# A change to a kernel

A Trainium2 kernel in raw Bass. Each change is traced through the code before it is run; then its result is given, and at the end why.

## The inputs

From the reference program:

~~~python
D_MODEL = 1024
BATCH = 1
SEQ = 256
DEPTH = 4
DEC_BATCH = 8
DEC_SEQ = 4
PAST_LEN = 2048
PAGE_SIZE = 128
N_MIXERS = 3
LAYER_MIXER = tuple(i % N_MIXERS for i in range(DEPTH))
N_GDN = LAYER_MIXER.count(0)
N_MLA = LAYER_MIXER.count(1)
N_MLSTM = LAYER_MIXER.count(2)
GDN_HEADS = D_MODEL // 128
GDN_DK = 128
GDN_DV = 128
GDN_CONV = 4
GDN_CHUNK = 64
GDN_QKV = GDN_HEADS * (2 * GDN_DK + GDN_DV)
GDN_Z = GDN_HEADS * GDN_DV
MLA_HEADS = D_MODEL // 128
MLA_NOPE = 128
MLA_ROPE = 64
MLA_V = 128
MLA_Q_RANK = 3 * D_MODEL // 8
MLA_KV_RANK = D_MODEL // 4
MLA_SCALE = (MLA_NOPE + MLA_ROPE) ** -0.5
ROPE_THETA = 10000.0
Q_BLOCK = 128
ML_HEADS = 4
ML_DK = D_MODEL // (2 * ML_HEADS)
ML_DV = D_MODEL // ML_HEADS
ML_CHUNK = 64
ML_QK = ML_HEADS * ML_DK
ML_V = ML_HEADS * ML_DV
D_FF = ((8 * D_MODEL // 3 + 127) // 128) * 128
EPS = 1e-6
kernel_name = 'hybrid_gdn_mla_mlstm_macaron_step'
~~~

The reference program's inputs, by name, type and shape:

~~~text
x_prompt: float32 [1, 256, 1024]
x_sample: float32 [8, 4, 1024]
state_gdn_S: float32 [2, 8, 8, 128, 128]
state_gdn_conv: float32 [2, 8, 3, 3072]
cache_mla_latent: float32 [1, 160, 128, 256]
cache_mla_rope: float32 [1, 160, 128, 64]
state_mlstm_C: float32 [1, 8, 4, 128, 256]
state_mlstm_n: float32 [1, 8, 4, 128]
state_mlstm_m: float32 [1, 8, 4]
page_table: int32 [8, 16]
norm_gains: float32 [4, 6, 1024]
w_ffn_up: float32 [4, 2, 1024, 5632]
w_ffn_down: float32 [4, 2, 2816, 1024]
gdn_w_in: float32 [2, 1024, 4112]
gdn_conv_w: float32 [2, 4, 3072]
gdn_a_log: float32 [2, 8]
gdn_dt_bias: float32 [2, 8]
gdn_norm_w: float32 [2, 128]
gdn_w_out: float32 [2, 1024, 1024]
mla_w_in: float32 [1, 1024, 704]
mla_q_norm: float32 [1, 384]
mla_kv_norm: float32 [1, 256]
mla_w_uq: float32 [1, 384, 1536]
mla_w_ukv: float32 [1, 256, 2048]
mla_w_out: float32 [1, 1024, 1024]
mlstm_w_in: float32 [1, 1024, 3080]
mlstm_i_bias: float32 [1, 4]
mlstm_f_bias: float32 [1, 4]
mlstm_w_out: float32 [1, 1024, 1024]
~~~

## The kernel

This version passes the check below. Parts that the changes do not touch are left out, as marked.

~~~python
from contextlib import ExitStack
import numpy as np
import concourse.bass as bass
from concourse import mybir
F32 = mybir.dt.float32
F32R = mybir.dt.float32r
I32 = mybir.dt.int32
ALU = mybir.AluOpType
ACT = mybir.ActivationFunctionType
AX = mybir.AxisListType
P = 128
D = 1024
KC = D // P
SEQ = 256
NB, NT = 8, 4
# ... lines 16 to 23 left out
CH = 64
HG = 8
# ... lines 26 to 38 left out
def tables():
# ... lines 40 to 89 left out
    base = [("ident", np.eye(P, dtype=np.float32)), ("turn", np.eye(P, CH, dtype=np.float32)), ("ones", np.ones((P, P), np.float32))]
    return {"c_base": pack(base), "c_gdn": pack(gdn), "c_mla": pack(mla), "c_mlstm": pack(mls)}
SIGNALS = {
    "gdn": dict(
        g_tab_in=48, g_conv_in=16, g_conv_out=32, g_s_in0=64, g_s_in1=64, g_s_out0=64, g_s_out1=64, g_sp_out=16,
        g_hist_turned=1, g_tail_turned=6, g_ss=2, g_cols=1, g_zt=2, g_zs=4, g_d=2, g_kq=2, g_t=8, g_s1=2, g_s2=1, g_s3=1, g_s4=1, g_s5=2,
        g_s6=1, g_s7=1, g_x_done=10, g_z_done=10, g_xt_done=10, g_u=4, g_w=4, g_ws=6, g_qs=4, g_su=8, g_ay=4, g_ot=6, g_ssu=16, g_ssu_copied=8, g_ay_copied=2,
# ... lines 97 to 100 left out
        g_s_o=1, g_r=10, g_we=4, g_y=6, g_s=8, g_o=4, g_mq=3, g_f=6, g_o_split=6, g_s_new=8, g_s_odd=8,
# ... lines 102 to 171 left out
def trunk(nc, a, subs):
# ... lines 173 to 194 left out
    def once(eng, name, v):
        eng.wait_ge(sem(name), v + before(name))
    with ctx:
# ... lines 198 to 206 left out
        ident, swapped, ones = base[:, 0:P], base[:, CH:CH + P], base[:, P + CH:2 * P + CH]
# ... lines 208 to 214 left out
        psum = ctx.enter_context(nc.psum_tensor("psum", [P, 8, 512], F32))
# ... lines 216 to 277 left out
        def act_split_half(act, u, part):
            half = slice(H * part, H * part + H)
# ... lines 280 to 291 left out
        def pe_unit(pe, u, outs, hi, lo, start, stop, i=0, ready=None, late=0, leave=None):
# ... lines 293 to 295 left out
            for m, out in enumerate(outs):
                if late and m == 1:
                    pe.wait_ge(ln_done, late)
                c = slice(m * P, min((m + 1) * P, n))
                for k in range(nk):
                    if ready is not None and m == 0:
# ... lines 302 to 306 left out
                if leave is not None and m == 0:
# ... lines 308 to 312 left out
        def act_second(act, n):
            u = second_of(n)
            if u is not None:
                act.wait_ge(raw_in[u % NRAW], 16 * (u // NRAW + 1))
                act.activation(spread(second_hi, u), packed(raw[u % NRAW], u), ACT.Copy).then_inc(second_hi_ready, 1)
        def dve_second(dve, n):
            u = second_of(n)
            if u is not None:
# ... lines 321 to 348 left out
        def pe_filled(pe, u, bank, count, cols=T):
            pe.wait_ge(hi_ready, u + 1)
            buf = w_hi[slot(u)]
            for _ in range(count):
                pe.matmul(psum[:, bank, 0:cols], buf[:, 0:P], buf[:, 256:256 + cols], start=True, stop=True)
# ... lines 354 to 387 left out
        first_half, last_half = slice(0, H), slice(H, KC)
# ... lines 389 to 426 left out
        def act_enter(act, n):
            l, g = subs[n][1], pre_gain(subs[n])
            for k in range(KC):
# ... lines 430 to 435 left out
                elif k in (2, 4):
# ... lines 437 to 508 left out
        def dve_update(dve, n):
            dve.wait_ge(r_ready, 2 * n + 2)
            t = sem("x_term")
            def chunk(i):
                w_ = KC // cuts(n + 1)
                c = slice(w_ * i, w_ * i + w_)
# ... lines 515 to 518 left out
        def pe_out(pe, n, u0, hi, lo, ready, first=0):
# ... lines 520 to 544 left out
        def pe_ffn(pe, n):
            u0, f0 = ubase[n], nffn[n] * PAIRS
            def pair(j, i, jj):
                s = 4 * ((j + 1) % 2)
                if jj is None or jj >= 2:
# ... lines 550 to 604 left out
        def dve_ffn(dve, n):
            u0, f0 = ubase[n], nffn[n] * PAIRS
            def pair(j, i, first=False, second=False):
# ... lines 608 to 623 left out
                sl = slice(2 * j, 2 * j + 2) if isinstance(i, int) else bass.ds(4 * i + 2 * j, 2)
# ... lines 625 to 641 left out
        SP, PE, ACTE, DVE, POOL = {"ffn": sp_ffn}, {"ffn": pe_ffn}, {"ffn": act_ffn}, {"ffn": dve_ffn}, {}
        token_tiles = [(slice(0, P), a["x_prompt"][0, 0:P, :], a["y_prompt"][0, 0:P, :]),
                       (slice(P, 2 * P), a["x_prompt"][0, P:2 * P, :], a["y_prompt"][0, P:2 * P, :]),
                       (slice(SEQ, T), a["x_sample"].rearrange("b t d -> (b t) d"),
# ... lines 646 to 653 left out
        if any(q[0] == "gdn" for q in subs):
# ... lines 655 to 687 left out
            assert w[0] <= mix_words, (w[0], mix_words)
            w[0] = w4
            Vb, Kb, KD = (carve("g_" + q, [P, 2, 2, 4, P]) for q in ("vb", "kb", "kd"))
            assert w[0] <= mix_words, (w[0], mix_words)
            flat_f = fbuf[:].rearrange("p a b t -> p (a b t)")
            chist = flat_f[:, 0:576].rearrange("p (k t) -> p k t", k=3 * HG)
            R = [flat_f[:, 512 * g:512 * g + 512].rearrange("p (q i) -> p q i", q=8) for g in range(2)]
            SSU = [flat_f[:, 512 * q:512 * q + 512] for q in range(2)]
            FT = [flat_f[:, 512 * g:512 * g + P].rearrange("p (h i) -> p h i", h=4) for g in range(2)]
            w[0] = w4 + 2 * 2048
            FT += [carve(f"g_ft{k}", [P, 4, P])[:] for k in range(4)]
            w[0] = w4
            O = carve("g_o", [P, 2, 2, 4, P])
            S, SE = carve("g_s", [P, HG, P]), carve("g_se", [P, HG, P])
            w[0] = w1 + 2048
            Ym = carve("g_ym", [P, 2, NB, P])
            w[0] = w1 + 4096
            junk = carve("g_junk", [P, 8, P])
            karea, varea = HG * T, 2 * HG * T
            WT = nc.alloc_sbuf_tensor_at("g_wt", [P, 2, 2, 8, CH], F32, offset=free_at + 4 * karea)
            U = nc.alloc_sbuf_tensor_at("g_u", [P, 2, 2, 4, P], F32, offset=free_at + 4 * varea)
            KQM = [[nc.alloc_sbuf_tensor_at(f"g_kqm{g}{q}", [P, 4, NB, 2, NS], F32,
                                            offset=split_at + 4 * UNIT * (NSPL * (1 - g) + q)) for q in range(NSPL)] for g in range(2)]
            xspare = [nc.alloc_sbuf_tensor_at(f"g_xn{q}", [P, KC * T], F32, offset=xn_at + 4 * KC * T * q) for q in range(2)]
            flat2 = lambda v: v[:].rearrange("p k t -> p (k t)")
            slots = [flat2(y), flat2(sq), xspare[0][:], xspare[1][:]]
            S0 = [slots[h // 2][:, h % 2 * 1024:h % 2 * 1024 + 1024].rearrange("p (b e) -> p b e", b=NB) for h in range(HG)]
            KDs, RHS, Ys, Os = (v[:, 2048:2304].rearrange("p (g e) -> p g e", g=2) for v in slots)
            q4 = qkv[:].rearrange("p (a h) t -> p a h t", a=3)
        def gt(name):
            o, n, r = table["c_gdn"][name]
            return gtab[0:r, o:o + n]
        rows8 = lambda r: y[0:HG, r, :]
        smp = lambda v: v[..., SEQ:T]
# ... lines 722 to 731 stand in the diff
            gi, u0 = subs[n][2], ubase[n]
            for u in range(u0, u0 + NRAW):
                sp_unit(sp, u)
            once(sp, "unit_used", u0)
            sp.dma_start(gtab[:], a["c_gdn"]).then_inc(sem("g_tab_in"), 16)
            sp.dma_start(gsm[:, 0:1], a["gdn_dt_bias"][gi].rearrange("(h o) -> h o", o=1)).then_inc(sem("g_tab_in"), 16)
            sp.dma_start(gsm[:, 1:2], a["gdn_a_log"][gi].rearrange("(h o) -> h o", o=1)).then_inc(sem("g_tab_in"), 16)
            sp.dma_start(crow[:], a["state_gdn_conv"][gi].rearrange("b j c -> (b j) c")).then_inc(sem("g_conv_in"), 16)
            for u in range(u0 + NRAW, u0 + 17 + 2):
                sp_unit(sp, u)
                if u == u0 + 10:
                    state_in(sp, gi, (2, 3))
            once(sp, "g_trow_ready", 6)
            sp.dma_start(a["gdn_conv_p"][gi, 0], trow[0:3, :]).then_inc(sem("g_conv_out"), 16)
            sp.dma_start(a["gdn_conv_s"][gi].rearrange("b j c -> (b j) c"), trow[3:27, :]).then_inc(sem("g_conv_out"), 16)
            sp.wait_ge(unit_used, u0 + 17)
            state_in(sp, gi, (4,))
            once(sp, "g_x_done", 3)
            state_in(sp, gi, (5,))
            once(sp, "g_xt_done", 2)
            state_in(sp, gi, (6,))
            once(sp, "g_z_done", 4)
            state_in(sp, gi, (7,))
            once(sp, "g_d", 2)
            once(sp, "g_s1", 1)
            once(sp, "g_t", 1)
            state_in(sp, gi, (0,))
            once(sp, "g_t", 2)
            state_in(sp, gi, (1,))
            once(sp, "g_s5", 2)
            for u in range(u0 + 19, u0 + 21):
                sp_unit(sp, u)
            once(sp, "g_conv_out", 32)
            for g in (1, 0):
                for hh in range(4):
                    h = 4 * g + hh
                    once(sp, ("g_s_new", "g_s_odd")[hh % 2], 4 * (1 - g) + 3 + hh // 2)
                    sp.dma_start(a["gdn_S_s"][gi, :, h].rearrange("b d e -> d b e"), S0[h]).then_inc(sem(f"g_s_out{g}"), 16)
            once(sp, "g_s", 8)
# ... lines 771 to 777 left out
        def pool_gdn(pool, n):
            u0 = ubase[n]
            pool.wait_ge(unit_used, u0 + 17)
            for g in (1, 0):
# ... lines 782 to 784 left out
                for b in range(NB):
                    src = q4[:, 0:2, 4 * g:4 * g + 4, SEQ + NT * b:SEQ + NT * b + NT].rearrange("p a h t -> p h a t")
                    last = pool.tensor_copy(kqm[:, :, b, :, NT * b:NT * b + NT], src)
# ... lines 788 to 800 left out
            def added(k):
                g, half, hh = 1 - k // 8, k // 4 % 2, k % 4
                once(pool, "g_ssu_copied", k // 2 + 1)
                v = S0[4 * g + hh][:, 4 * half:4 * half + 4, :]
                pool.tensor_tensor(v, v, SSU[k // 2 % 2].rearrange("q (b e) -> q b e", b=4), ALU.add).then_inc(sem("g_s_odd"), 1)
            for c in range(4):
                if c > 0:
                    added(4 * c + 1)
                if c < 3:
                    once(pool, "g_s", 2 * c + 2)
# ... lines 811 to 822 left out
        def pe_gdn(pe, n):
            gi, u0 = subs[n][2], ubase[n]
            pe_enter(pe, n, [(0, psum[:, m, 0:T], tile(m)) for m in range(2)] + [(1, psum[0:32 + HG, 4, 0:T], slice(0, 32 + HG))])
            once(pe, "g_conv_in", 16)
            for k in range(3 * HG):
                last = pe.transpose(psum[:, 6 + k // 12, (k % 12) * 24:(k % 12) * 24 + 24],
                                    crow[:, k * P:(k + 1) * P], ident[0:24, 0:24])
            last.then_inc(sem("g_hist_turned"), 1)
            for t in range(1, GDN_TURNS):
# ... lines 832 to 837 left out
                elif t == 10:
# ... lines 839 to 844 left out
            tails_turned(pe, 0)
            products(pe, 1)
            tails_turned(pe, 1)
            inverse_first(pe, 0)
            z_tile(pe, n, 6)
            tails_turned(pe, 2)
            inverse_first(pe, 1)
            inverse_z(pe, 1)
            z_tile(pe, n, 7)
            inverse_x(pe, 1)
            sample_pairs(pe)
            inverse_z(pe, 2)
            sample_small(pe, 0)
            inverse_x(pe, 2)
            turned(pe, 0)
            sample_small(pe, 1)
            inverse_z(pe, 3)
            turned(pe, 1)
            inverse_x(pe, 3)
            turned(pe, 2)
            sample_small(pe, 2)
            inverse_z(pe, 4)
            turned(pe, 3)
            sample_old(pe, n, 1)
            inverse_x(pe, 4)
            turned(pe, 4)
            inverse_z(pe, 5)
            turned(pe, 5)
            turned(pe, 6)
            turned(pe, 7)
            sample_old(pe, n, 0)
            inverse_x(pe, 5)
            solved(pe, 0)
            sample_solved(pe)
            solved(pe, 1)
# ... lines 880 to 891 stand in the diff
            wh, wl = wview(w_hi[slot(u0 + 17)], u0 + 17), wview(w_lo[slot(u0 + 17)], u0 + 17)
            for g in range(2):
                once(pe, "g_o_split", 3 * g + 3)
                for m in range(2):
                    out, c = psum[:, m, 0:T], slice(m * P, (m + 1) * P)
                    for k in range(4 * g, 4 * g + 4):
                        pe.matmul(out, wh[:, k, c], xn_hi[:, k, :], start=k == 0, stop=False)
                        pe.matmul(out, wh[:, k, c], xn_lo[:, k, :], start=False, stop=False)
                        last = pe.matmul(out, wl[:, k, c], xn_hi[:, k, :], start=False, stop=k == KC - 1)
            last.then_inc(unit_used, 1)
            pe_out(pe, n, u0 + 17, xn(xn_hi), xn(xn_lo), None, first=1)
        def squares_summed(pe, j):
            if j == 0:
                once(pe, "g_hist", 1)
            once(pe, "g_sq", j + 5)
            for h in (2 * j, 2 * j + 1):
                for a_ in range(2):
                    out = psum[96:96 + HG, 7, 0:T] if a_ else psum[64:64 + 2 * HG, 6, 0:T]
                    last = pe.matmul(out, gt("pickcol")[:, (15 - h if a_ else 7 - h):23 - h], SQ[:, a_, h, :],
                                     start=h == 0, stop=h == 7)
                    if h == 7:
                        last.then_inc(sem("g_ss"), 1)
        def gate_cols(pe):
            once(pe, "g_rows", 2)
            once(pe, "g_egx", 1)
            once(pe, "g_gate_read", 2)
            once(pe, "g_ssr", 1)
            stacked, pick = y[0:STACK, GG, :], ident[0:STACK, :].rearrange("r (k a h) -> r k a h", k=4, a=4)
            for p in range(2):
                pe.matmul(psum[:, 4, 64 * p:64 * p + 32], stacked[:, tile(p)], pick[:, :, 0:2, 0:4], start=True, stop=True)
                for e in range(2):
                    pe.matmul(psum[halves(e), 4, 64 * p + 32:64 * p + 64], stacked[:, chunk(p, 1 - e)], pick[:, :, 0:2, 4:8],
                              start=True, stop=True)
            for q in range(4):
# ... lines 926 to 944 left out
        def tails_turned(pe, r):
# ... lines 946 to 948 left out
            for q in (2 * r, 2 * r + 1):
                if q >= 2:
                    once(pe, "g_trow_ready", q - 1)
                for k in range(4 * q, 4 * q + 4):
                    last = pe.transpose(psum[0:27, 2 + q % 2, (k % 4) * P:(k % 4 + 1) * P], tail[:, k, :], ident)
# ... lines 954 to 983 left out
        def turned(pe, t):
# ... lines 985 to 988 left out
            elif t < 6 and v == 0:
                once(pe, "g_tv", t // 2)
            elif t < 6:
                once(pe, "g_tk", t // 2 + 1)
            for hh in range(4):
                if g == 0:
                    last = pe.transpose(psum[:, TBANK[t], hh * P:(hh + 1) * P], q4[:, 1 + v, hh, tile(p)], ident)
                else:
                    for e in range(2):
                        last = pe.matmul(psum[halves(e), TBANK[t], hh * P:(hh + 1) * P], q4[:, 1 + v, 4 + hh, chunk(p, 1 - e)],
                                         ident, start=True, stop=True)
            last.then_inc(sem("g_t"), 1)
        def sample_pairs(pe):
# ... lines 1002 to 1015 left out
            for v in range(2):
                for g in range(2):
                    for hh in range(4):
                        c = 256 * v + g * P
                        last = pe.matmul(psum[quarter(hh), 1, c:c + P], smp(q4[:, 1 + v, 4 * g + hh, :]), ident,
# ... lines 1021 to 1055 left out
        def sample_small(pe, k):
# ... lines 1057 to 1063 left out
            last.then_inc(sem(f"g_s{2 + k}"), 1)
# ... lines 1065 to 1110 left out
        def sample_update(pe, ks):
            for k in ks:
# ... lines 1113 to 1116 left out
                else:
                    once(pe, ("g_s_new", "g_ssu_copied")[k % 2], k // 2)
                pe.matmul(psum[:, k % 2, :].rearrange("q (b e) -> q b e", b=4), KDs[quarter(hh), g, :],
                          Ym[quarter(hh), g, 4 * half:4 * half + 4, :], start=True, stop=True).then_inc(sem("g_ssu"), 1)
        def chain(pe, c):
# ... lines 1122 to 1125 left out
            else:
                once(pe, "g_s", 2 * c)
                for hh in range(4):
                    for g in range(2):
                        last = pe.matmul(psum[halves(e ^ g), SUBANK[g], hh * P:(hh + 1) * P], WT[:, g, e, 2 * hh + p, :],
                                         S[:, 4 * g + hh, :], start=True, stop=True)
                        if hh == 3:
                            last.then_inc(sem("g_ws"), 1)
                if c == 2:
                    once(pe, "g_qe", 2)
                for hh in range(4):
                    for g in range(2):
                        last = pe.matmul(psum[halves(e ^ g), QSBANK[g], hh * P:(hh + 1) * P], q4[:, 0, 4 * g + hh, chunk(p, e)],
                                         S[:, 4 * g + hh, :], start=True, stop=True)
                        if e == 1 and hh == 3:
                            last.then_inc(sem("g_qs"), 1)
                sample_update(pe, range(4 * c, 4 * c + 2))
                once(pe, "g_y", 2 * c)
            for hh in range(4):
                for g in range(2):
                    last = pe.matmul(psum[:, SUBANK[g], hh * P:(hh + 1) * P], KD[halves(e ^ g), g, p, hh, :],
                                     U[halves(e ^ g), g, p, hh, :], start=True, stop=True)
                    if hh == 3:
                        last.then_inc(sem("g_su"), 1)
            if c == 2:
                once(pe, "g_o", 2)
                once(pe, "g_ay_copied", 2)
            for hh in range(4):
                for g in range(2):
                    last = pe.matmul(psum[halves(e ^ g), AYBANK[g], hh * P:(hh + 1) * P], M2[g][halves(e ^ g), hh, p, 0, :],
                                     U[halves(e ^ g), g, p, hh, :], start=True, stop=True)
                    if e == 1 and hh == 3:
                        last.then_inc(sem("g_ay"), 1)
            if c == 0:
                once(pe, "g_we", 4)
            sample_update(pe, range(4 * c + 2 * (c > 0), 4 * c + 4))
        def outputs_turned(pe, k):
# ... lines 1163 to 1173 stand in the diff
            last.then_inc(sem("g_ot"), 1)
        def act_gdn(act, n):
            gi, u0 = subs[n][2], ubase[n]
            by_token = lambda v: v.rearrange("p k (b t) -> p k b t", b=NB)
            def first_tap(i):
                slot_, r = i % 2, V_CONV + gi * 4 * 3 * HG + 2 * i
                if i >= 2:
                    once(act, "g_conv", i - 1)
                    act.activation(by_token(cbuf[:, slot_, :, 3 + SEQ:CW])[:, :, :, 0:3], by_token(chist[:, 2 * i:2 * i + 2, :]),
                                   ACT.Copy).then_inc(sem("g_hist_in"), 1)
                    once(act, "g_hist_in", i - 1)
                    once(act, "g_silu", i - 1)
                else:
                    once(act, "g_cbuf_set", 1)
                once(act, "g_evac", GDN_ORDER.index(i) + 1)
                for k in range(2):
                    last = act.activation(cacc[:, slot_, k, 0:CW - 3], cbuf[:, slot_, k, 0:CW - 3], ACT.Copy,
                                          scale=vec[:, r + k:r + k + 1])
                last.then_inc(sem("g_tap"), 1)
                act.activation(tail[:, 2 * i:2 * i + 2, 0:3], cbuf[:, slot_, :, SEQ:SEQ + 3], ACT.Copy)
                act.activation(by_token(tail[:, 2 * i:2 * i + 2, 3:27]), by_token(cbuf[:, slot_, :, 3 + SEQ:CW])[:, :, :, 4:7],
                               ACT.Copy).then_inc(sem("g_tail"), 1)
            act_split(act, u0 + 3)
            act_root(act, 2 * n)
            first_tap(0)
            act_gates(act, 0)
            for t in range(1, GDN_TURNS):
                i = GDN_ORDER[t]
                act_split(act, u0 + 3 + t)
                if t == 2:
                    act_gates(act, 1)
                    conv_silu(act, 0)
                if i < 12:
                    first_tap(i)
# ... lines 1208 to 1233 left out
            def z_silu(j):
# ... lines 1235 to 1238 left out
                act.activation(gz[:, 2 * j:2 * j + 2, :], gz[:, 2 * j:2 * j + 2, :], ACT.Silu).then_inc(sem("g_zs"), 1)
# ... lines 1240 to 1295 left out
            def square(src, c, spare):
                return act.activation(spare, src, ACT.Square, accum_out=MS[:, c:c + 1])
# ... lines 1298 to 1302 left out
            def hi(k):
                p, g = (None, None, 0, 0, 1, 1)[k], k % 2
                once(act, "g_f", OUT_ORDER.index(k) + 1)
                if k == OUT_ORDER[0]:
                    once(act, "g_s_out1", 64)
                cols = slice(SEQ, T) if p is None else tile(p)
                act.activation(xn_hi[:, 4 * g:4 * g + 4, cols], FT[k], ACT.Copy
                               ).then_inc(sem("g_o_hi"), 1)
            def update_copied(k):
                once(act, "g_ssu", k + 1)
                if k > 4:
                    once(act, "g_s_odd", k // 2 - 1)
                act.activation(SSU[k // 2 % 2], psum[:, 1, :], ACT.Copy).then_inc(sem("g_ssu_copied"), 1)
            def q_scaled(p):
                for g in range(2):
                    once(act, "g_qs", 2 * p + g + 1)
                    for hh in range(4):
                        c = 8 * p + 4 * g + hh
                        rows = slice(0, P) if p else halves(1 - g)
                        last = act.activation(O[rows, g, p, hh, :], psum[rows, QSBANK[g], hh * P:(hh + 1) * P], ACT.Copy,
                                              scale=CE[rows, 3, c:c + 1])
                    last.then_inc(sem("g_qe"), 1)
            def squared(p, g, heads=range(4), whole=True):
                once(act, "g_o", 2 * p + g + 1)
# ... lines 1327 to 1338 left out
            act.activation(S[:, 4:8, :].rearrange("q h e -> q (h e)"), psum[:, SUBANK[1], :], ACT.Copy).then_inc(sem("g_s"), 1)
            once(act, "g_s_o", 1)
            for g in range(2):
                last = square(Os[:, g, :], 16 + g, junk[:, g, :])
            last.then_inc(sem("g_ms"), 1)
            update_copied(1)
            root(0, slice(16, 18))
            for g in range(2):
                act.activation(Os[:, g, :], Os[:, g, :], ACT.Copy, scale=RO[:, 16 + g:17 + g]).then_inc(sem("g_on"), 1)
# ... lines 1348 to 1350 left out
            for g in range(2):
                once(act, "g_ay", g + 1)
                act.activation(O[halves(g), g, 0].rearrange("q h e -> q (h e)"), psum[halves(g), AYBANK[g], :], ACT.Copy
# ... lines 1354 to 1359 left out
            root(1, slice(0, 8))
# ... lines 1361 to 1365 left out
            root(2, slice(8, 16))
            normed(1, 0)
            for k in OUT_ORDER:
# ... lines 1369 to 1401 left out
        def dve_gdn(dve, n):
# ... lines 1403 to 1443 left out
            dve.tensor_copy(ident_r[:], ident)
# ... lines 1445 to 1464 left out
            for t in range(1, GDN_TURNS):
# ... lines 1466 to 1477 left out
                elif t == 3:
# ... lines 1479 to 1520 left out
            def k_scaled(t):
                g, p = t // 4, t // 2 % 2
                once(dve, "g_t", t + 1)
                cols = slice(8 * p + 4 * g, 8 * p + 4 * g + 4)
# ... lines 1525 to 1556 left out
            xt_copy(2)
            once(dve, "g_s3", 1)
            dve.tensor_tensor(Rs[:], psum[:, 0, 320:384].rearrange("q (g i) -> q g i", g=2),
                              gt("slevel")[:, None, :].to_broadcast([P, 2, NS]), ALU.mult).then_inc(sem("g_s_r"), 1)
            once(dve, "g_conv_out", 32)
            k_scaled(0)
            masked_z(3)
            xt_copy(3)
            k_scaled(2)
            masked_z(4)
            xt_copy(4)
            k_scaled(4)
            masked_z(5)
            k_scaled(6)
            xt_copy(5)
            once(dve, "g_s5", 2)
            dve.tensor_tensor(Os, two(psum[:, 0, 0:256]), sc(3), ALU.mult)
            step(dve.tensor_tensor(Ys, two(psum[:, 0, 256:512]), sc(1), ALU.mult))
            once(dve, "g_s_kv", 1)
            dve.tensor_tensor(RHS, RHS, Ys, ALU.subtract).then_inc(sem("g_s_rhs"), 1)
            for g in range(2):
                for e in range(2):
                    once(dve, "g_w", 2 * g + e + 1)
                    dve.tensor_copy(WT[:, g, e ^ g].rearrange("q n i -> q (n i)"), psum[:, WBANK[g][e], :]).then_inc(sem("g_we"), 1)
            once(dve, "g_s7", 1)
            dve.tensor_tensor(Os, Os, two(psum[:, 1, 256:512]), ALU.add).then_inc(sem("g_s_o"), 1)
            def updated(k):
                g, half, hh = 1 - k // 8, k // 4 % 2, k % 4
                once(dve, "g_ssu", k + 1)
                once(dve, "g_s0d", 4 * (1 - g) + hh + 1)
                v = S0[4 * g + hh][:, 4 * half:4 * half + 4, :]
                dve.tensor_tensor(v, v, psum[:, 0, :].rearrange("q (b e) -> q b e", b=4), ALU.add).then_inc(sem("g_s_new"), 1)
            def mean(k, cs):
                once(dve, "g_ms", (1, 3, 5)[k])
                stt(out=MS[:, cs], in0=MS[:, cs], scalar=1.0 / P, in1=QE[:, cs], op0=ALU.mult, op1=ALU.add
                    ).then_inc(sem("g_mq"), 1)
# ... lines 1593 to 1599 stand in the diff
            def low(k):
                p, g = (None, None, 0, 0, 1, 1)[k], k % 2
                once(dve, "g_o_hi", OUT_ORDER.index(k) + 1)
                cols = slice(SEQ, T) if p is None else tile(p)
                dve.tensor_tensor(xn_lo[:, 4 * g:4 * g + 4, cols], FT[k],
                                  xn_hi[:, 4 * g:4 * g + 4, cols].bitcast(F32), ALU.subtract).then_inc(sem("g_o_split"), 1)
            def state_added(c, g):
                once(dve, "g_su", 2 * c + g + 1)
                sv = S[:, 4 * g:4 * g + 4, :]
                if c == 0:
                    last = dve.tensor_copy(sv, four(psum[:, SUBANK[g], :]))
                else:
                    once(dve, "g_se", 2 * (c - 1) + g + 1)
                    last = dve.tensor_tensor(sv, SE[:, 4 * g:4 * g + 4, :], four(psum[:, SUBANK[g], :]), ALU.add)
                last.then_inc(sem("g_s"), 1)
            for c in range(4):
                p, e = c // 2, c % 2
                if c > 0:
                    for g in range(2):
                        once(dve, "g_ws", 2 * (c - 1) + g + 1)
                        yv = U[halves(e ^ g), g, p]
                        dve.tensor_tensor(yv, yv, four(psum[halves(e ^ g), SUBANK[g], :]), ALU.subtract).then_inc(sem("g_y"), 1)
                    updated(4 * c)
                for g in range(1 if c in (0, 3) else 2):
                    state_added(c, g)
                if c == 0:
                    updated(0)
                    mean(0, slice(16, 18))
                if e == 1:
                    for g in range(2):
                        once(dve, "g_ay", 2 * p + g + 1)
                        once(dve, "g_qe", 2 * p + g + 1)
                        rows = slice(0, P) if p else halves(1 - g)
                        dve.tensor_tensor(O[rows, g, p], O[rows, g, p], four(psum[rows, AYBANK[g], :]), ALU.add
                                          ).then_inc(sem("g_o"), 1)
                if c == 2:
                    mean(1, slice(0, 8))
                if c < 3:
                    updated(4 * c + 2)
# ... lines 1639 to 1657 stand in the diff
                low(k)
            once(dve, "g_s_out0", 64)
            for i in range(H):
                if i == H - 1:
                    dve_second(dve, n + 1)
                dve_split(dve, u0 + 17 + i + 1)
                dve_take_y(dve, n, i)
        def gates(dve, step):
            once(dve, "g_lnp", 1)
            once(dve, "g_alog", 1)
            both = y[0:HG, SP_:SP_ + 2, :]
            step(dve.scalar_tensor_tensor(out=both, in0=both, scalar=0.0, in1=y[0:HG, AB:AB + 2, :], op0=ALU.max, op1=ALU.add))
            dve.tensor_scalar(rows8(LNB), rows8(SP_ + 1), -1.0, None, ALU.mult)
            dve.tensor_scalar(y[32:32 + HG, GG, :], rows8(SP_ + 1), -1.0, None, ALU.mult)
            step(dve.tensor_scalar(rows8(AB), rows8(SP_), gsm[:, 2:3], -1.0, ALU.mult, ALU.mult))
            step(dve.tensor_tensor_scan(rows8(GG), gt("keep"), rows8(AB), 0.0, ALU.mult, ALU.add))
            g64 = rows8(GG)[:, 0:SEQ].rearrange("h (c i) -> h c i", i=CH)
            g4 = smp(rows8(GG)).rearrange("h (b t) -> h b t", b=NB)
            dve.tensor_copy(gsm[:, 4:8, None], g64[:, :, CH - 1:CH])
            dve.tensor_copy(gsm[:, 8:16, None], g4[:, :, NT - 1:NT]).then_inc(sem("g_gl"), 1)
            dve.tensor_tensor(rows8(GB), rows8(GG), rows8(LNB), ALU.add).then_inc(sem("g_rows"), 1)
        def gate_ends(dve):
            ends = y[64:64 + HG, GG, :]
            g64 = rows8(GG)[:, 0:SEQ].rearrange("h (c i) -> h c i", i=CH)
            g4 = smp(rows8(GG)).rearrange("h (b t) -> h b t", b=NB)
            dve.tensor_tensor(ends[:, 0:SEQ].rearrange("h (c i) -> h c i", i=CH),
                              g64[:, :, CH - 1:CH].to_broadcast([HG, 4, CH]), g64, ALU.subtract)
            dve.tensor_tensor(smp(ends).rearrange("h (b t) -> h b t", b=NB),
                              g4[:, :, NT - 1:NT].to_broadcast([HG, NB, NT]), g4, ALU.subtract).then_inc(sem("g_rows"), 1)
        def hist(dve, i):
            for k in range(2):
                last = dve.tensor_copy(cbuf[:, i % 2, k, 3 + SEQ:CW].rearrange("p (b t) -> p b t", b=NB)[:, :, 0:3],
                                       chist[:, 2 * i + k, :].rearrange("p (b t) -> p b t", b=NB))
            last.then_inc(sem("g_cbuf_half"), 1)
# ... lines 1692 to 1695 left out
        if any(q[0] == "mlstm" for q in subs):
# ... lines 1697 to 1722 left out
            LFT = [lf[:, 512 * k:512 * k + 512].rearrange("p (h i) -> p h i", h=4) for k in range(4)]
            LFS = [lf[:, 2048 + P * g:2048 + P * g + P].rearrange("p (h i) -> p h i", h=4) for g in range(2)]
# ... lines 1725 to 1737 left out
        def sp_mlstm(sp, n):
# ... lines 1739 to 1748 left out
            for u in range(u0 + NRAW, u0 + 13):
                sp_unit(sp, u)
                h = {5: 1, 6: 2, 7: 3, 8: 0}.get(u - u0)
                if h is not None:
# ... lines 1753 to 1791 left out
        def pe_mlstm(pe, n):
            u0 = ubase[n]
            pe_enter(pe, n, [(0, psum[:, m, 0:T], tile(m)) for m in range(2)] + [(1, psum[0:32 + LH, 4, 0:T], slice(0, 32 + LH))])
            once(pe, "l_tab_in", 80)
            pe.transpose(psum[:, 6, 0:NB * LH], nrow[:], ident[0:NB * LH, 0:NB * LH]).then_inc(sem("l_n_turned"), 1)
            for i in range(1, 8):
                if 2 <= i < 6:
                    once(pe, "l_kq", i - 1)
                elif i >= 6:
# ... lines 1801 to 1844 left out
            pe_filled(pe, u0 + 13, 2, 13)
            pe_filled(pe, u0 + 13, 2, 4, T // 2)
# ... lines 1847 to 1850 left out
            for g in range(2):
                if g == 1:
                    once(pe, "l_o_split", 6)
                for m in range(2):
                    if g == 0 and m == 1:
                        once(pe, "l_o_last", 2)
                    out, c = psum[:, m, 0:T], slice(m * P, (m + 1) * P)
# ... lines 1858 to 1863 left out
            pe.transpose(psum[0:LH + NB * LH, 7, 0:P], nall[:], ident).then_inc(sem("l_n_turned"), 1)
            pe_out(pe, n, u0 + 13, xn(xn_hi), xn(xn_lo), None, first=1)
        def ml_columns(pe, n):
# ... lines 1867 to 1872 left out
            for r, row in enumerate((LA, LWJ, LNT)):
                c = 9 * r
                for p in range(2):
                    pe.transpose(psum[:, 7, c + 4 * p:c + 4 * p + 4], rows4(row)[:, tile(p)], ident[0:LH, 0:LH])
# ... lines 1877 to 1903 left out
        def ml_samples(pe):
# ... lines 1905 to 1913 left out
            for h in range(LH):
                last = pe.matmul(bank[quarter(h), 2 * NS:2 * NS + P], smp(lkq[:, h, :]), ident, start=True, stop=True)
# ... lines 1916 to 1972 left out
        def ml_keys_turned(pe, p):
            once(pe, "l_hn", p + 1)
            for h in range(LH):
                last = pe.transpose(psum[:, 2 + p, h * P:(h + 1) * P], lkq[:, h, tile(p)], ident)
# ... lines 1977 to 1982 left out
        def ml_turned(pe, k):
            it, g = ((0, 0), (1, 0), (0, 1), (1, 1), (None, None))[k]
            if k < 4:
                once(pe, "l_cpe", (1, 3, 2, 4)[k])
                for q in range(4):
                    h, e = 2 * g + q // 2, q % 2
                    last = pe.transpose(psum[:, LOBANK[3 * g + it], q * P:(q + 1) * P], Hn[:, it, h, tile(e)], ident)
            else:
                once(pe, "l_hs", 1)
                once(pe, "l_f", 1)
                for e in range(2):
                    last = pe.transpose(psum[:, 4, tile(e)], Hs[:, tile(e)], ident)
            last.then_inc(sem("l_ot"), 1)
        def act_mlstm(act, n):
# ... lines 1997 to 2000 left out
            for i in range(1, 8):
# ... lines 2002 to 2015 left out
                elif i == 2:
# ... lines 2017 to 2019 left out
                elif i == 5:
# ... lines 2021 to 2034 left out
            def weights(h):
                once(act, "l_d", h + 1)
                src = psum[:, 2 + h % 2, :]
                act.activation(WST[:, h, 0:SEQ], src[:, 0:SEQ], ACT.Exp, bias=LCOL[:, h:h + 1])
                act.activation(WST[:, h, SEQ:384], src[:, SEQ:384], ACT.Exp, bias=LCOL[:, LH + h:LH + h + 1]
# ... lines 2040 to 2072 left out
            def high(k):
                it, g = l_item(k)
                once(act, "l_f", k + 1)
                src, cols = (LFS[g], slice(SEQ, T)) if it is None else (LFT[2 * it + g], tile(it))
                act.activation(xn_hi[:, 4 * g:4 * g + 4, cols], src, ACT.Copy).then_inc(sem("l_o_hi"), 1)
# ... lines 2078 to 2093 left out
        def dve_mlstm(dve, n):
# ... lines 2095 to 2116 left out
            dve.tensor_copy(identL[:], ident)
# ... lines 2118 to 2133 left out
            for i in range(8):
# ... lines 2135 to 2160 left out
                elif i == 4:
# ... lines 2162 to 2170 left out
            def updated(qs):
                for q in qs:
                    h, b = updated_state(q)
                    c = 27 + NS * h + NT * b + NT - 1
                    once(dve, "l_u", q + 1)
                    dve.scalar_tensor_tensor(out=Cin[h][:, b, :], in0=Cin[h][:, b, :], scalar=LCOL[:, c:c + 1],
                                             in1=psum[:, 6 + q % 2, 0:LC + 1], op0=ALU.mult, op1=ALU.add
                                             ).then_inc(sem("l_c_new"), 1)
# ... lines 2179 to 2209 left out
            updated(range(0, 6))
            denominators(0)
            updated(range(6, 12))
# ... lines 2213 to 2215 left out
            updated(range(12, 18))
            denominators(1)
            updated(range(18, 24))
# ... lines 2219 to 2221 left out
            def gated(k):
                it, g = l_item(k)
                once(dve, "l_ot", (1, 2, 5, 3, 4, 5)[k])
                once(dve, "l_sg", 2 + 2 * g)
                gate = lo[:, 4 * g:4 * g + 4, :]
                if it is None:
                    ins = dve.tensor_tensor(by_head(LFS[g]), smallT[:, 2 * g:2 * g + 2], by_head(smp(gate)), ALU.mult)
                else:
                    ins = dve.tensor_tensor(LFT[2 * it + g], psum[:, LOBANK[k], :].rearrange("p (h i) -> p h i", h=4),
                                            gate[:, :, tile(it)], ALU.mult)
                ins.then_inc(sem("l_f"), 1)
            def low(k):
                it, g = l_item(k)
                once(dve, "l_o_hi", k + 1)
                src, cols = (LFS[g], slice(SEQ, T)) if it is None else (LFT[2 * it + g], tile(it))
                dve.tensor_tensor(xn_lo[:, 4 * g:4 * g + 4, cols], src, xn_hi[:, 4 * g:4 * g + 4, cols].bitcast(F32),
                                  ALU.subtract).then_inc(sem("l_o_split"), 1)
            updated(range(24, 28))
            o_last(6)
            updated(range(28, 30))
            for k in range(2):
                gated(k)
            updated(range(30, 32))
            gated(2)
            o_last(7)
            for k in range(3):
                low(k)
            for k in range(3, 6):
                gated(k)
            for k in range(3, 6):
                low(k)
# ... lines 2253 to 2311 left out
        LSLOTS, RSLOTS = 4, 3
# ... lines 2313 to 2321 left out
        def sp_mla(sp, n):
# ... lines 2323 to 2332 left out
            for b in range(NB):
                if b < 2:
                    sp.wait_ge(lo_ready, u0 + 5 + 2 * b)
                elif b < LSLOTS:
# ... lines 2337 to 2360 left out
        def pool_mla(pool, n):
# ... lines 2362 to 2364 left out
            for b in range(NB):
# ... lines 2366 to 2368 left out
                elif b >= RSLOTS:
# ... lines 2370 to 2379 left out
        def pe_mla(pe, n):
# ... lines 2381 to 2385 left out
            for out, c in ((psum[:, 7, 0:T], slice(0, P)), (psum[0:ROPE, 6, 0:T], slice(P, P + ROPE))):
# ... lines 2387 to 2400 left out
            for q in range(4):
                if q == 3:
                    pe.wait_ge(r_ready, 2 * n + 1)
                for j in range(4):
                    h, rc = 2 * q + j // 2, j % 2
                    last = pe.transpose(psum[:, q, j * P:(j + 1) * P], wkv[:, rc, h * 256:h * 256 + P], ident)
# ... lines 2407 to 2412 left out
            for i in range(4):
# ... lines 2414 to 2416 left out
                elif i >= 2:
# ... lines 2418 to 2421 left out
                for j, (c0, m) in enumerate(((0, P), (P, ROPE), (192, P), (192 + P, ROPE))):
                    if i == 0 and j == 1:
                        once(pe, "a_croot", 2)
                    elif i == 0 and j == 2:
                        once(pe, "a_craw", 3)
                    out = psum[0:m, b + j, 0:T]
                    for k in range(3):
                        if i == 0 and j == 0:
                            once(pe, "a_cq_split", k + 1)
                        c = slice(c0, c0 + m)
# ... lines 2432 to 2459 left out
            for t, (cols, _, _) in enumerate(token_tiles):
                m = cols.stop - cols.start
                for k in range(2):
                    pe.transpose(psum[0:m, 6 + k, t * P:(t + 1) * P], ckvT[:, k, cols], ident)
            once(pe, "a_kr", 1)
            once(pe, "a_v", 1)
            for t, (cols, _, _) in enumerate(token_tiles):
                last = pe.transpose(psum[0:cols.stop - cols.start, 0, t * ROPE:(t + 1) * ROPE], krT[:, cols],
                                    ident[0:ROPE, 0:ROPE])
# ... lines 2469 to 2478 left out
            for b in range(NB):
# ... lines 2480 to 2485 left out
                else:
                    once(pe, "a_own_s", 1)
                    for t in range(2):
                        pe.transpose(psum[0:NB, 0, t * 160:t * 160 + P], sst[:, t, :], ident)
                        last = pe.transpose(psum[0:NB, 0, t * 160 + P:t * 160 + 160], ost[:, t, :], ident[0:NS, 0:NS])
# ... lines 2491 to 2499 left out
        def head_scores(pe, h):
            if h > 0:
                once(pe, "a_pm", h)
            for i in range(2):
                out = psum[:, 5, i * P:i * P + (i + 1) * P]
                qs = slice(i * P, (i + 1) * P)
# ... lines 2506 to 2508 left out
        def head_turned(pe, h):
# ... lines 2510 to 2512 left out
            for j in range(3):
                last = pe.transpose(psum[:, 3, j * P:(j + 1) * P], pm[:, j * P:(j + 1) * P], ident)
            last.then_inc(sem("a_p_turned"), 1)
        def head_attend(pe, h):
            once(pe, "a_pt", h + 1)
            out, vh = psum[:, 3, :], slice(h * P, (h + 1) * P)
# ... lines 2519 to 2528 left out
        def pages_turned(pe, b):
            once(pe, f"a_lat_in{b % LSLOTS}", 16 * NP * (b // LSLOTS + 1))
            for f in range(10):
# ... lines 2532 to 2536 left out
                for j in range(4):
                    if f < 8:
                        src = page_at(b % LSLOTS, f // 2 * 4 + j)[:, f % 2 * P:(f % 2 + 1) * P]
                    else:
                        r = (f - 8) * 8 + 2 * j
                        src = ropes[b % RSLOTS][:, r:r + 2, :].rearrange("p j r -> p (j r)")
                    last = pe.transpose(psum[:, e % 3, j * P:(j + 1) * P], src, ident)
# ... lines 2544 to 2559 left out
        def probs_turned(pe, b):
# ... lines 2561 to 2563 left out
            for j in range(4):
                last = pe.transpose(psum[:, 6, j * P:(j + 1) * P], sP[:, j * P:(j + 1) * P], ident)
# ... lines 2566 to 2577 left out
        def samples_folded(pe):
            once(pe, "a_c", 1)
            pe.transpose(psum[0:NS, 1, NB:2 * NB], mix[:, 1, 4, :], ident[0:NB, 0:NB])
            pe.transpose(psum[:, 1, 0:NB], mix[:, 1, 0:4, :].rearrange("p j q -> p (j q)"), ident[0:NB, 0:NB]
# ... lines 2582 to 2588 left out
            for e in range(2):
                half = slice(e * KVR, (e + 1) * KVR)
# ... lines 2591 to 2598 left out
            for rc in range(2):
                for e in range(2):
                    last = pe.transpose(psum[:, 5, (2 * rc + e) * P:(2 * rc + e + 1) * P], OLt[:, e, tile(rc)], ident)
# ... lines 2602 to 2611 left out
            for e in range(2):
                last = pe.transpose(psum[:, 7, tile(e)], So[:, e, :], ident)
# ... lines 2614 to 2619 left out
        def act_mla(act, n):
# ... lines 2621 to 2676 left out
            copy = lambda dst, src: act.activation(dst, src, ACT.Copy)
# ... lines 2678 to 2724 left out
        def dve_mla(dve, n):
# ... lines 2726 to 2772 left out
            for k in range(2):
                rs = slice(k * P, (k + 1) * P)
# ... lines 2775 to 2794 left out
            def low(h):
                once(dve, "a_o_hi", h + 1)
                dve.tensor_tensor(xn_lo[:, h, 0:SEQ], psum[:, 3, 0:SEQ], xn_hi[:, h, 0:SEQ].bitcast(F32), ALU.subtract
                                  ).then_inc(sem("a_o_low"), 1)
# ... lines 2799 to 2814 left out
            for b in range(NB):
# ... lines 2816 to 2824 left out
                if b + 1 < NB:
                    sample_max(b + 1)
                    low(b)
# ... lines 2828 to 2848 left out
            low(NB - 1)
# ... lines 2850 to 2861 left out
        for src, r0, cnt in ((a["norm_gains"].rearrange("l n (k p) -> (l n k) p", p=P), V_GAIN, NGAIN),
# ... lines 2863 to 2867 left out
            while r < cnt:
                q = r0 + r
                m = min(cnt - r, P - q % P)
                vec_rows.append((vt[q % P:q % P + m, q // P, :], src[r:r + m, :]))
# ... lines 2872 to 2878 left out
        def pe_load(pe):
# ... lines 2880 to 2884 left out
            pe.transpose(psum[:, 5, 0:P], vt[:, 0, :], ident).then_inc(vec_turned, 1)
            for t, (cols, _, _) in enumerate(token_tiles):
                m = cols.stop - cols.start
                pe.wait_ge(sem(f"x_in{t}"), 16)
                for k in range(KC):
                    out = psum[:, 2 * t + k // H, (k % H) * m:(k % H) * m + m] if t < 2 else psum[:, 4, k * m:(k + 1) * m]
                    last = pe.transpose(out, xin(t)[0:m, k * P:(k + 1) * P], ident[0:m, 0:m])
# ... lines 2892 to 2894 left out
        def pe_vectors(pe):
            pe.wait_ge(sem("vec_in"), 16 * (len(vec_rows) - 1))
            for c in range(1, 4):
                m = min(P, V_ALL - c * P)
                last = pe.transpose(psum[:, 2, c * P:c * P + m], vt[0:m, c, :], ident[0:m, 0:m])
# ... lines 2900 to 2909 left out
        def pe_rows(pe):
            def turn(src, bank, t, h, done):
                cols = token_tiles[t][0]
                for q in range(H):
                    last = pe.transpose(psum[0:cols.stop - cols.start, bank, q * P:(q + 1) * P], src[:, H * h + q, cols], ident)
                last.then_inc(done, 1)
            def sums(src, first, last):
                for t, (cols, _, _) in enumerate(token_tiles):
                    ins = pe.matmul(psum[0:cols.stop - cols.start, 5, t:t + 1], src[:, cols], ones[:, 0:1],
# ... lines 2919 to 2938 left out
        def _(sp):
            sp.dma_start(base[:], a["c_base"]).then_inc(sem("base_in"), 16)
            for t, (cols, src, _) in enumerate(token_tiles):
                sp.dma_start(xin(t)[0:cols.stop - cols.start], src).then_inc(sem(f"x_in{t}"), 16)
            sp_unit(sp, 0)
            sp_unit(sp, 1)
            for dst, src in vec_rows[1:]:
                sp.dma_start(dst, src).then_inc(sem("vec_in"), 16)
# ... lines 2947 to 2949 left out
            for t, (cols, _, dst) in enumerate(token_tiles):
                for h in range(2):
                    part = slice(512 * h, 512 * h + 512)
# ... lines 2953 to 2956 left out
        def _(pe):
            pe_load(pe)
            for n, sub in enumerate(subs):
                here[0] = n
                PE[sub[0]](pe, n)
                if n < LAST:
                    pe.wait_ge(y_copied, H * n + 2)
                    pe_filled(pe, ubase[n + 1], 2, 16)
            pe_rows(pe)
        @block.scalar
        def _(act):
            act.dma_start(*vec_rows[0]).then_inc(sem("gains_in"), 16)
            for t, h in ((0, 0), (0, 1), (1, 1)):
                load_half(act, lambda out, src: act.activation(out, src, ACT.Copy), t, h)
# ... lines 2971 to 2987 left out
            for j in range(1, 6):
                keep_x(act, lambda out, src: act.activation(out, src, ACT.Copy), j, x_kept)
# ... lines 2990 to 3061 left out
~~~

## The check

Each version is built for the chip and then run in the instruction-level simulator with its race detector on. The run must end, and the outputs must be finite and agree with the reference within bounds. A version can fail by a data race, a semaphore race, a deadlock, NaN or inf, wrong values, a read of memory that it has not written, or a refusal by the build. The simulator fills memory that was never written with NaN and refuses most reads of bytes that still belong to an earlier tile.

## Change 1, to the kernel above

~~~diff
--- before.py
+++ after.py
@@ -722,10 +722,11 @@
         tile = lambda p: slice(p * P, (p + 1) * P)
         chunk = lambda p, e: slice(p * P + e * CH, p * P + e * CH + CH)
         LNB, GG, GB, SP_, AB = 0, 1, 2, 4, 6
-        STACK, OUT_ORDER = 96 + HG, (2, 4, 0, 3, 5, 1)
+        STACK, OUT_ORDER = 96 + HG, (0, 2, 4, 1, 3, 5)
+        o_cols = lambda k: slice(k * P, (k + 1) * P) if k < 2 else slice(0, 4 * P)
         DBANK, KQBANK, ZBANK, XBANK, XTBANK = ((2, 3), (4, 5)), (6, 7), (2, 6), (4, 5), (3, 7)
         TBANK, UBANK, WBANK = (1, 1, 1, 1, 1, 1, 4, 5), ((2, 4), (3, 7)), ((5, 6), (0, 2))
-        SUBANK, QSBANK, AYBANK, OBANK = (4, 5), (2, 6), (3, 7), (2, 6, 4, 5, 3, 7)
+        SUBANK, QSBANK, AYBANK, OBANK = (4, 5), (2, 6), (3, 7), (2, 2, 4, 6, 3, 7)
         halves = lambda e: slice(e * CH, (e + 1) * CH)
         quarter = lambda q: slice(q * NS, (q + 1) * NS)
         def sp_gdn(sp, n):
@@ -880,12 +881,14 @@
             sample_output(pe)
             for c in range(4):
                 chain(pe, c)
-            for k in range(6):
-                if k == 4:
-                    once(pe, "g_ssu_copied", 8)
-                    pe_filled(pe, u0 + 17, 1, 10)
+            for k in range(4):
                 outputs_turned(pe, k)
-            pe_filled(pe, u0 + 17, 1, 13)
+            once(pe, "g_o", 3)
+            pe_filled(pe, u0 + 17, 3, 19)
+            for k in range(4, 6):
+                outputs_turned(pe, k)
+            once(pe, "g_ssu_copied", 8)
+            pe_filled(pe, u0 + 17, 1, 12)
             once(pe, "g_s_new", 8)
             once(pe, "g_s_odd", 8)
             pe.wait_ge(lo_ready, u0 + 18)
@@ -1163,11 +1166,11 @@
             p, g = (None, None, 0, 0, 1, 1)[k], k % 2
             if k == 0:
                 once(pe, "g_qe", 4)
-            elif k in (2, 3):
-                once(pe, "g_s", k + 5)
+            elif k == 2:
+                once(pe, "g_s", 7)
             once(pe, ("g_on", "g_on", "g_on_p", "g_on_p", "g_on", "g_on_d")[k], (1, 2, 1, 2, 3, 1)[k])
             if p is None:
-                last = pe.transpose(psum[:, OBANK[k], 0:P], Os[:, g, :], ident)
+                last = pe.transpose(psum[:, OBANK[k], o_cols(k)], Os[:, g, :], ident)
             else:
                 for hh in range(4):
                     last = pe.transpose(psum[:, OBANK[k], hh * P:(hh + 1) * P], O[:, g, p, hh, :], (ident, swapped)[g])
@@ -1593,7 +1596,7 @@
             def gated(k):
                 p, g = (None, None, 0, 0, 1, 1)[k], k % 2
                 once(dve, "g_ot", k + 1)
-                src = psum[:, OBANK[k], 0:P] if p is None else psum[:, OBANK[k], :]
+                src = psum[:, OBANK[k], o_cols(k)]
                 cols = slice(SEQ, T) if p is None else tile(p)
                 stt(out=FT[k], in0=four(src), scalar=vec[:, V_GN + gi:V_GN + gi + 1], in1=gz[:, 4 * g:4 * g + 4, cols],
                     op0=ALU.mult, op1=ALU.mult).then_inc(sem("g_f"), 1)
@@ -1639,19 +1642,19 @@
             once(dve, "g_o", 4)
             step(dve.tensor_tensor(junk[:, 6:8, :], O[:, 1, 1, 2:4], O[:, 1, 1, 2:4], ALU.mult))
             dve.tensor_reduce(MS[:, 14:16], junk[:, 6:8, :], AX.X, ALU.add).then_inc(sem("g_ms"), 1)
+            once(dve, "g_zs", 4)
+            once(dve, "g_s_odd", 7)
+            gated(0)
             mean(2, slice(8, 16))
-            once(dve, "g_zs", 4)
+            updated(14)
+            state_added(3, 1)
             gated(2)
             once(dve, "g_ro", 3)
             dve.tensor_tensor(O[:, 1, 1], O[:, 1, 1], RO[:, 12:16, None].to_broadcast([P, 4, P]), ALU.mult).then_inc(sem("g_on_d"), 1)
-            state_added(3, 1)
-            updated(14)
             gated(4)
+            for k in OUT_ORDER[:3]:
+                low(k)
             once(dve, "g_s_odd", 8)
-            gated(0)
-            low(2)
-            low(4)
-            low(0)
             for k in OUT_ORDER[3:]:
                 gated(k)
             for k in OUT_ORDER[3:]:
~~~

### Trace

1. Hunks in order.
- H1: OUT_ORDER (2,4,0,3,5,1) becomes (0,2,4,1,3,5); new `o_cols`; OBANK (2,6,4,5,3,7) becomes (2,2,4,6,3,7). Item 1 moves from bank 6 to bank 2 columns 128:256, item 3 from bank 5 to bank 6.
- H2: pe_gdn turns items 0..3, waits g_o 3, runs 19 fillers into bank 3, turns items 4 and 5, waits g_ssu_copied 8, runs 12 fillers into bank 1.
- H3: the k==3 wait on g_s 8 is removed; sample transposes write `o_cols(k)`.
- H4: `gated` reads `psum[:, OBANK[k], o_cols(k)]`.
- H5: the DVE tail becomes g_zs 4, g_s_odd 7, gated(0), mean(2), updated(14), state_added(3,1), gated(2), the normalisation, gated(4), low(0,2,4), g_s_odd 8, gated(1,3,5), low(1,3,5).

2. Shapes. k=0 reads columns 0:128, k=1 128:256, k>=2 0:512, the whole bank as before. FT[0] and FT[1] are [P,4,32], which matches 128 columns. g_f and g_o_hi follow OUT_ORDER by `OUT_ORDER.index(k) + 1`, so the counts remain 6. `once(pe, "g_o_split", 3 * g + 3)` needs items 0,2,4 (all g=0) first, and low runs 0,2,4 first. Consistent.

3. Bank 2, shared by items 0 and 1. PE order: item 0 waits g_qe 4 and g_on 1, transposes into `psum[:, 2, 0:128]`, increments g_ot to 1. Item 1 waits `once(pe, "g_on", 2)` and transposes into `psum[:, 2, 128:256]`, g_ot to 2. g_on 1 and 2 come early on ACT, from the loop `act.activation(Os[:, g, :], ... scale=RO...)` after root(0). DVE gated(0) waits `once(dve, "g_ot", k + 1)`, that is g_ot 1, and reads `psum[:, 2, 0:128]` on all 128 partitions. Question: is that read ordered after item 1's write to the same bank? The Trainium skill, page "PSUM — Partial Sum Buffer", states that a TensorE write and a VectorE read on one bank and quadrant collide even at disjoint columns, so an order is required. g_ot 1 does not give it; an indirect chain must be sought.

4. What DVE has observed before gated(0). It has passed g_ay 4 and g_qe 4 in c=3, its own g_o 4, g_zs 4 and g_s_odd 7. g_ay 4 and g_qe 4 stem from chain(3), before any outputs_turned. g_s_odd comes from pool `added(k)` for odd k: the printed loop runs added(5), (9), (13), and the count is one per odd k. The seventh is k=13 if they run in order; it waits g_ssu_copied 13//2+1 = 7, from update_copied(13), which waits g_ssu 14. chain(3) issues `sample_update(pe, range(12, 14))`, then `range(14, 16)`, so g_ssu 14 is inside chain(3). z_silu's waits are left out, but g_zt has 2 increments and z_tile(6), z_tile(7) precede the chain by far. None of these shown carries knowledge of g_ot 2.

5. The reverse order. Does PE's item 1 wait for gated(0)? Its only wait is g_on 2; g_f is not waited on in the printed outputs_turned. So the write to bank 2 columns 128:256 and the DVE read of bank 2 columns 0:128 are unordered in both directions. In the old code item 1 used bank 6, and gated(0) came after gated(2) and gated(4), whose g_ot 5 covered it. Both protections go in this change. The bytes are disjoint, so only a bank-level view sees the conflict.

6. gated(1) reads bank 2 after g_ot 2; no later PE write to bank 2 is printed before `once(pe, "g_o_split", 3)`. The earlier reader of bank 2, q_scaled(1), is closed by g_qe 4 at k==0.

7. Item 3 in bank 6 = QSBANK[1]. Its last reader is q_scaled(1) g=1, which increments g_qe to 4, and PE waited g_qe 4 at k==0. The removed g_s 8 wait guarded bank 5, which PE's output turns no longer write. gated(3) waits g_ot 4. Sound.

8. Item 2 in bank 4 = SUBANK[0] waits g_s 7. g_s increments: c=0 one on DVE and one on ACT, c=1 and c=2 two each (6), c=3 g=0 the seventh, state_added(3,1) the eighth. The seventh is the bank 4 reader, as DVE issues it first in both versions.

9. Fillers into bank 3 = AYBANK[0]. The last reader is the c=3, g=0 add, which increments g_o to 3 (p=0 gave 1 and 2). `once(pe, "g_o", 3)` orders the fillers after it. ACT's g_ay copy of bank 3 was waited at c==2 by g_ay_copied 2. Item 4 overwrites all 512 columns afterwards; matmuls complete in program order by the Trainium skill, page "TensorE: Matmul & The Clock Gate". gated(4) waits g_ot 5. pe_filled waits hi_ready u0+18, now earlier; where ACT splits that unit is left out. The bank 1 fillers still follow g_ssu_copied 8.

10. FT[0] aliases SSU[0] (`flat_f[:, 0:128]`), FT[1] aliases SSU[1]. SSU index is k//2 % 2: k=13 gives 0, k=15 gives 1. The last reader of SSU[0] is added(13), the seventh g_s_odd, so `once(dve, "g_s_odd", 7)` closes gated(0); g_s_odd 8 precedes gated(1). ACT's last write of SSU[0], update_copied(13), is before added(13). Holds.

11. Deadlock search. gated(0) needs g_ot 1: PE passes chain(3), whose k=14 update waits g_s_new 7 (updated(12), issued within c=3) and k=15 waits g_ssu_copied 7; then g_qe 4. None depends on mean(2) as printed. g_s_odd 7 needs added(13) at pool c=3, after g_s 6. gated(2) needs item 2: g_s 7, g_on_p 1. Item 4 needs g_on 3 from normed(1,0) after root(2), which depends on mean(2), issued earlier. Item 5 needs g_on_d, issued before gated(4). hi(0) waits g_s_out1 64; SP issues those after g_s_new/g_s_odd 3 and 4, long met. The ACT place of update_copied(13) is left out. No cycle among printed lines.

12. updated(14) reads bank 0 after g_ssu 15; state_added(3,1) reads bank 5 after g_su 8 and g_se 6. PE rewrites bank 0 only after g_s_new 8. The xn_hi write in hi(0) keeps its g_s_out1 guard as first of OUT_ORDER. These close.

13. Weighing. Steps 6 to 12 close on printed waits, with some ACT lines unseen. The one open point is step 5: PE's item 1 transpose into bank 2 against DVE's gated(0) read of bank 2, with no semaphore path either way on any schedule. In time PE issues item 1 right after item 0 while DVE may be released by g_ot 1. The forecast is a PSUM bank conflict reported as a data race; the version would pass only if the detector tracks bytes and not banks.

Verdict before the run: it fails with a data race (chance of passing: 22 in 100).

### Result

The version failed with a data race.

~~~text
PsumBankConflict: PSUM bank conflict (core 0): DVE READ(psum) and the earlier PE WRITE(psum) both use PSUM bank 2, partitions 0-31, and nothing orders them: the earlier instruction is PE instruction #3485 and engine DVE is only synchronized with PE instructions through #3484.
Prior Instruction I-6190 :  PE Matmult wait:S[mix50]>=2 out=[dt.float32@psum_set+1152:[[4096, 128], [1, 128]]] in=[dt.float32@base_set:[[320, 128], [1, 128]], dt.float32@g_xn1_107_set+2176:[[2304, 128], [1, 128]]] start_tensor_calc=True stop_tensor_calc=True is_transpose=True tile_size=(128, 128) tile_position=(0, 0)  update:S[mix25]++1
Current Instruction I-23072 : DVE TensorScalarPtr wait:S[mix25]>=1 out=[dt.float32@fbuf_set:[[1152, 128], [1, 128]]] in=[dt.float32@psum_set+1024:[[4096, 128], [1, 128]], dt.float32@vec_set+384:[[391, 128], [1, 1]], dt.float32@g_z_57_set+256:[[2304, 128], [288, 4], [1, 32]]] op0=AluOpType.mult reverse0=False op1=AluOpType.mult reverse1=False apply_transpose=False is_tensor_scalar_addr=False is_scalar_tensor_tensor=True is_tensor_tensor_scan=False negate_second_output=False  update:S[mix87]++1
~~~

## Trying a fix

Step 5 found it: PE #3485 is item 1's transpose into `psum+1152`, while DVE's `gated(0)` at `psum+1024` waits for `g_ot` 1, hence only #3484. Item 0 must wait for `g_ot` 2, which closes their shared bank; no other two output items share one.

~~~diff
--- before.py
+++ after.py
@@ -1596,5 +1596,5 @@
             def gated(k):
                 p, g = (None, None, 0, 0, 1, 1)[k], k % 2
-                once(dve, "g_ot", k + 1)
+                once(dve, "g_ot", max(k + 1, 2))
                 src = psum[:, OBANK[k], o_cols(k)]
                 cols = slice(SEQ, T) if p is None else tile(p)
~~~

`g_ot` 2 comes from the last transpose into bank 2, so both item 0 and item 1 are ordered before `gated(0)`. Item 1 needs only `g_on` 2, which ACT gives without `gated(0)` or `mean(2)`, so no cycle appears; all increment counts stay. The remaining risk is a later conflict in the reordered DVE tail or the moved fillers, hidden so far by the first error and resting partly on left-out ACT lines. Chance of passing: 88 in 100.

The patched version passed the check.

The run bears out the cause, and no second fault showed. The patch cures the fault with the order needed, on `gated(0)` alone. It rules out only the overlap of that read with item 1's transpose, which the bank rule forbids; a separate free bank for item 1 would also remove this conflict (not run), but would take back that part of the packing. The moved fillers and the reordered DVE tail passed only together with it, and the patched version was not run on a chip.

## Why change 1 failed

The rule comes from the Trainium skill, page "PSUM — Partial Sum Buffer": two engines may not use one bank and quadrant unordered, even at disjoint columns. Before the change no other output item used item 1's bank 6, and `gated(0)` followed `gated(4)`, which waited for g_ot 5.

On a chip the outputs would be at risk whenever the two overlap (not run): that page gives a PSUM_COLLISION error, status 1004, and mostly wrong data for the reader.

The trace in hindsight. Step 5 decided it, building on step 3.

The result settles the doubt of step 13: the detector tracks banks, not only bytes. Steps 4, 9, 10 and 11 rested partly on left-out lines: the waits of `z_silu`, the pool's order of `added`, where ACT splits the unit for `pe_filled`, the place of `update_copied(13)`, and the lines of `root` and `normed`. The trace named no second fault, and the patched version, which differs only in the g_ot wait, showed none in the simulator.

To carry over. When a change packs two TensorE outputs into different columns of one PSUM bank and quadrant, check that each access of another engine to that bank and quadrant, a read of either output included, is ordered against both writes. Also check whether moving such an access earlier drops a higher wait that used to cover it.
